# Filler matmuls on the tensor engine around the last layer's transposes, router logits and rank products

A Trainium2 kernel in raw Bass, reviewed for correctness before it was run.

## The reference

~~~python
import math
import jax, jax.numpy as jnp
from jax import lax
import numpy as np
D_MODEL = 1024
BATCH = 1
SEQ = 256
DEPTH = 2
N_MIXERS = 2
N_A_LAYERS = (DEPTH + 1) // 2
N_B_LAYERS = DEPTH // 2
S5_WIDTH = D_MODEL // 2
S5_GROUP = 16
S5_GROUPS = S5_WIDTH // S5_GROUP
S5_STATE = 64
DT_MIN = 0.001
DT_MAX = 0.1
SB_HEAD_DIM = 64
SB_HEADS = D_MODEL // SB_HEAD_DIM
Q_BLOCK = 128
D_FF = 7 * D_MODEL // 2
N_EXPERTS = 8
TOP_K = 2
NORM_EPS = 1e-6
kernel_name = "hybrid_s5_stickbreaking_moe_sandwich_adaln"
def rmsnorm(x, g):
    xf = x.astype(jnp.float32)
    xf = xf * lax.rsqrt(jnp.mean(xf * xf, axis=-1, keepdims=True) + NORM_EPS)
    return xf.astype(x.dtype) * g
def swiglu(h, w_gate_up, w_down):
    gate, up = jnp.split(h @ w_gate_up, 2, axis=-1)
    return (jax.nn.silu(gate) * up) @ w_down
def _complex_linear_combine(left, right):
    a1r, a1i, b1r, b1i = left
    a2r, a2i, b2r, b2i = right
    return (a2r * a1r - a2i * a1i,
            a2r * a1i + a2i * a1r,
            a2r * b1r - a2i * b1i + b2r,
            a2r * b1i + a2i * b1r + b2i)
def s5_mixer(h, w_in, lam_re, lam_im, b_re, b_im, c_re, c_im, d_skip, log_step, w_out):
    bsz, seq, _ = h.shape
    f32 = jnp.float32
    lam_re, lam_im = lam_re.astype(f32), lam_im.astype(f32)
    b_re, b_im = b_re.astype(f32), b_im.astype(f32)
    c_re, c_im = c_re.astype(f32), c_im.astype(f32)
    u = (h @ w_in).astype(f32).reshape(bsz, seq, S5_GROUPS, S5_GROUP)
    step = jnp.exp(log_step.astype(f32))[:, None]
    mag = jnp.exp(lam_re * step)
    lb_re = mag * jnp.cos(lam_im * step)
    lb_im = mag * jnp.sin(lam_im * step)
    den = lam_re * lam_re + lam_im * lam_im
    coef_re = ((lb_re - 1.0) * lam_re + lb_im * lam_im) / den
    coef_im = (lb_im * lam_re - (lb_re - 1.0) * lam_im) / den
    bb_re = coef_re[..., None] * b_re - coef_im[..., None] * b_im
    bb_im = coef_re[..., None] * b_im + coef_im[..., None] * b_re
    bu_re = jnp.einsum("blgh,gph->blgp", u, bb_re)
    bu_im = jnp.einsum("blgh,gph->blgp", u, bb_im)
    a_re = jnp.broadcast_to(lb_re, (1, seq) + lb_re.shape)
    a_im = jnp.broadcast_to(lb_im, (1, seq) + lb_im.shape)
    _, _, s_re, s_im = lax.associative_scan(
        _complex_linear_combine, (a_re, a_im, bu_re, bu_im), axis=1)
    y = (jnp.einsum("blgp,ghp->blgh", s_re, c_re)
         - jnp.einsum("blgp,ghp->blgh", s_im, c_im)
         + d_skip.astype(f32) * u)
    y = jax.nn.gelu(y.reshape(bsz, seq, S5_WIDTH)).astype(h.dtype)
    val, gate = jnp.split(y @ w_out, 2, axis=-1)
    return val * jax.nn.sigmoid(gate)
def stick_breaking_attention(h, w_qkv, w_out):
    bsz, seq, _ = h.shape
    qkv = (h @ w_qkv).reshape(bsz, seq, 3, SB_HEADS, SB_HEAD_DIM)
    q = jnp.transpose(qkv[:, :, 0], (0, 2, 1, 3))
    k = jnp.transpose(qkv[:, :, 1], (0, 2, 1, 3))
    v = jnp.transpose(qkv[:, :, 2], (0, 2, 1, 3))
    scale = 1.0 / math.sqrt(SB_HEAD_DIM)
    out_blocks = []
    for blk in range(seq // Q_BLOCK):
        t0 = blk * Q_BLOCK
        n_keys = t0 + Q_BLOCK
        z = jnp.einsum("bhqd,bhkd->bhqk", q[:, :, t0:n_keys],
                       k[:, :, :n_keys]).astype(jnp.float32) * scale
        t_pos = t0 + jnp.arange(Q_BLOCK)[:, None]
        s_pos = jnp.arange(n_keys)[None, :]
        strict = s_pos < t_pos
        log_keep = jnp.where(strict, jax.nn.log_sigmoid(-z), 0.0)
        log_keep_after = lax.cumsum(log_keep, axis=3, reverse=True) - log_keep
        weight = jnp.where(strict, jnp.exp(jax.nn.log_sigmoid(z) + log_keep_after), 0.0)
        out_blocks.append(jnp.einsum("bhqk,bhkd->bhqd", weight.astype(v.dtype),
                                     v[:, :, :n_keys]))
    o = jnp.concatenate(out_blocks, axis=2)
    o = jnp.transpose(o, (0, 2, 1, 3)).reshape(bsz, seq, D_MODEL)
    return o @ w_out
def moe_swiglu(h, w_router, b_router, w_gate_up, w_down):
    bsz, seq, d = h.shape
    tok = h.reshape(bsz * seq, d)
    logits = (tok @ w_router).astype(jnp.float32) + b_router.astype(jnp.float32)
    probs = jax.nn.softmax(logits, axis=-1)
    top_p, top_i = lax.top_k(probs, TOP_K)
    top_p = top_p / jnp.sum(top_p, axis=-1, keepdims=True)
    gates = jnp.sum(jax.nn.one_hot(top_i, N_EXPERTS, dtype=jnp.float32)
                    * top_p[..., None], axis=1)
    out = jnp.zeros_like(tok)
    for e in range(N_EXPERTS):
        out = out + gates[:, e:e + 1].astype(tok.dtype) * swiglu(tok, w_gate_up[e], w_down[e])
    return out.reshape(bsz, seq, d)
def setup_inputs(seed: int = 0) -> dict:
    key = jax.random.key(seed)
    ks = jax.random.split(key, 24)
    f32 = jnp.float32
    def nrm(k, shape, std):
        return std * jax.random.normal(k, shape, f32)
    d, w, g, p, hh = D_MODEL, S5_WIDTH, S5_GROUPS, S5_STATE, S5_GROUP
    return {
        "x": nrm(ks[0], (BATCH, SEQ, d), 1.0),
        "c": nrm(ks[1], (BATCH, d), 1.0),
        "ada_w": nrm(ks[2], (DEPTH, d, 6 * d), d ** -0.5),
        "ada_b": nrm(ks[3], (DEPTH, 6 * d), 0.02),
        "norm_g": 1.0 + nrm(ks[4], (DEPTH, 4, d), 0.02),
        "s5_w_in": nrm(ks[5], (N_A_LAYERS, d, w), d ** -0.5),
        "s5_lambda_re": -0.5 + nrm(ks[6], (N_A_LAYERS, g, p), 0.01),
        "s5_lambda_im": math.pi * jnp.arange(p, dtype=f32) + nrm(ks[7], (N_A_LAYERS, g, p), 0.01),
        "s5_b_re": nrm(ks[8], (N_A_LAYERS, g, p, hh), (2.0 * hh) ** -0.5),
        "s5_b_im": nrm(ks[9], (N_A_LAYERS, g, p, hh), (2.0 * hh) ** -0.5),
        "s5_c_re": nrm(ks[10], (N_A_LAYERS, g, hh, p), 0.5 ** 0.5),
        "s5_c_im": nrm(ks[11], (N_A_LAYERS, g, hh, p), 0.5 ** 0.5),
        "s5_d": nrm(ks[12], (N_A_LAYERS, g, hh), 1.0),
        "s5_log_step": jax.random.uniform(ks[13], (N_A_LAYERS, g), f32,
                                          math.log(DT_MIN), math.log(DT_MAX)),
        "s5_w_out": nrm(ks[14], (N_A_LAYERS, w, 2 * d), w ** -0.5),
        "sb_w_qkv": nrm(ks[15], (N_B_LAYERS, d, 3 * d), d ** -0.5),
        "sb_w_out": nrm(ks[16], (N_B_LAYERS, d, d), d ** -0.5),
        "ffn_w_gate_up": nrm(ks[17], (N_A_LAYERS, d, 2 * D_FF), d ** -0.5),
        "ffn_w_down": nrm(ks[18], (N_A_LAYERS, D_FF, d), D_FF ** -0.5),
        "moe_w_router": nrm(ks[19], (N_B_LAYERS, d, N_EXPERTS), d ** -0.5),
        "moe_b_router": nrm(ks[20], (N_B_LAYERS, N_EXPERTS), 0.01),
        "moe_w_gate_up": nrm(ks[21], (N_B_LAYERS, N_EXPERTS, d, 2 * D_FF), d ** -0.5),
        "moe_w_down": nrm(ks[22], (N_B_LAYERS, N_EXPERTS, D_FF, d), D_FF ** -0.5),
    }
def reference(x, c, ada_w, ada_b, norm_g, s5_w_in, s5_lambda_re, s5_lambda_im,
              s5_b_re, s5_b_im, s5_c_re, s5_c_im, s5_d, s5_log_step, s5_w_out,
              sb_w_qkv, sb_w_out, ffn_w_gate_up, ffn_w_down,
              moe_w_router, moe_b_router, moe_w_gate_up, moe_w_down):
    c_act = jax.nn.silu(c)
    for i in range(DEPTH):
        j = i // N_MIXERS
        mod = (c_act @ ada_w[i] + ada_b[i])[:, None, :]
        shift_m, scale_m, gate_m, shift_f, scale_f, gate_f = jnp.split(mod, 6, axis=-1)
        h = rmsnorm(x, norm_g[i, 0]) * (1.0 + scale_m) + shift_m
        if i % N_MIXERS == 0:
            y = s5_mixer(h, s5_w_in[j], s5_lambda_re[j], s5_lambda_im[j], s5_b_re[j],
                         s5_b_im[j], s5_c_re[j], s5_c_im[j], s5_d[j], s5_log_step[j],
                         s5_w_out[j])
        else:
            y = stick_breaking_attention(h, sb_w_qkv[j], sb_w_out[j])
        x = x + gate_m * rmsnorm(y, norm_g[i, 1])
        h = rmsnorm(x, norm_g[i, 2]) * (1.0 + scale_f) + shift_f
        if i % 2 == 0:
            y = swiglu(h, ffn_w_gate_up[j], ffn_w_down[j])
        else:
            y = moe_swiglu(h, moe_w_router[j], moe_b_router[j], moe_w_gate_up[j], moe_w_down[j])
        x = x + gate_f * rmsnorm(y, norm_g[i, 3])
    return x
_drawn_inputs = setup_inputs
def setup_inputs(seed=0):
    import zlib
    import numpy as np
    out = dict(_drawn_inputs(seed))
    spreads = {}
    factors = {}
    for name, (base, spread) in spreads.items():
        noise = np.random.default_rng([zlib.crc32(name.encode()), seed]).standard_normal(out[name].shape)
        drawn = base * np.exp(spread * noise) if base else spread * noise
        out[name] = __import__('jax').numpy.asarray(drawn.astype(out[name].dtype))
    for name, factor in factors.items():
        out[name] = (out[name] * factor).astype(out[name].dtype)
    return out
~~~

## The kernel before

This version passed the check below.

Parts that the change does not touch are left out, as marked.

~~~python
import math
from contextlib import ExitStack
import concourse.bass as bass
from concourse import mybir
F32 = mybir.dt.float32
F32R = mybir.dt.float32r
I32 = mybir.dt.int32
U32 = mybir.dt.uint32
ALU = mybir.AluOpType
ACT = mybir.ActivationFunctionType
AX = mybir.AxisListType
P = 128
D = 1024
KD = D // P
SEQ = 256
TT = SEQ // P
W5 = D // 2
NBLK = W5 // P
HG = 16
NS = 64
TPB = 4
NT = NBLK * TPB
HEADS = 16
DH = 64
FF = 7 * D // 2
FB = FF // 512
NE = 8
EPS = 1e-6
ROOT_D = 32.0
assert ROOT_D ** 2 == D
MODS = 12
RING = 7
GRAN = 4096
ARENA = 13580
MAGIC = 12582912.0
TWO_PI = 2 * math.pi
SIN_SCALE = TWO_PI * (1 - 2e-7)
G_BANK, U_BANK, T_BANK, S_BANK, Y_BANK = 0, 1, 2, 3, 4
TAIL = 32
TAIL_GATE, TAIL_UP, TAIL_T = 0, 128, 256
PER_EXPERT = 3 * FB
PER_PAIR = 2 * PER_EXPERT
PAIRS = NE // 2
W2 = 64
BODY_ORDER = ((0, 1, 2, 3, 4), (0, 1, 2, 3, 4), (1, 0, 2, 3, 4), (2, 1, 0, 4, 3))
# ... lines 46 to 53 left out
PAIR_AT = {item: i for i, item in enumerate(pair_order())}
assert len(PAIR_AT) == PER_PAIR
AHEAD = 5
# ... lines 57 to 62 left out
ADA_PLACES = ((0, 1, 2, 3, 7, 8, 9, 10, 13, 14, 15, 16), (18, 19, 20, 21, 42, 43, 44, 45, 54, 55, 56, 57))
N_WIN = 4
WOUT_PLACES = (11, 12)
N_FFN0 = 17
N_FFN = 21
N_QKV = 46
N_SBOUT = 52
N_MOE = 58
# ... lines 71 to 74 left out
CHUNK = 4
NC = SEQ // CHUNK
# ... lines 77 to 81 left out
def program(nc, x, c, ada_w, ada_b, norm_g, s5_w_in, s5_lambda_re, s5_lambda_im, s5_b_re, s5_b_im,
# ... lines 83 to 85 left out
    with ctx:
        def sb(name, shape, dt=F32):
            return ctx.enter_context(nc.sbuf_tensor(name, shape, dt))
        def sem(name):
            return ctx.enter_context(nc.semaphore(name))
        ps = ctx.enter_context(nc.psum_tensor("ps", [P, 8, 512], F32))
        x_sb = sb("x_sb", [P, TT, D])
        hn = sb("hn", [P, TT, D])
        ident = sb("ident", [P, P])
        ones = sb("ones", [P, P])
        tri = sb("tri", [P, 2 * P])
# ... lines 97 to 111 left out
        with ExitStack() as first:
            ring, hT, gg, junk, tbuf, arena = (first.enter_context(nc.sbuf_tensor(name, shape, F32)) for name, shape in (
                ("ring", [P, RING, GRAN]), ("hT", [P, KD, SEQ]), ("gg", [P, D]), ("junk", [P, D]), ("tbuf", [P, D]),
                ("arena", [P, ARENA])))
        with ExitStack() as second:
            def sb2(name, shape):
                return second.enter_context(nc.sbuf_tensor(name, shape, F32))
# ... lines 119 to 123 left out
        with ExitStack() as third:
            def sb3(name, shape):
                return third.enter_context(nc.sbuf_tensor(name, shape, F32))
# ... lines 127 to 163 left out
        wv = ring[:, RING - 1, :].rearrange("p (i t n) -> p i t n", i=2, t=NT)
        state = [hn[:, i, :].rearrange("p (t c) -> p t c", t=NT) for i in range(2)]
        yT = hT[:, 0:NBLK, :]
        u_raw = hn[:, 0, :].rearrange("p (b j c) -> p b j c", b=NBLK, j=CHUNK)
        yg = cosT
        lags = tbuf[:, 0:896].rearrange("p (b k h) -> p b k h", b=NBLK, k=2 * CHUNK - 1)
        skips = tbuf[:, 896:1024].rearrange("p (b h) -> p b h", b=NBLK)
        same = rows[:, 512:544]
        TOEP_BANKS = (2, 3, 2, 3)
# ... lines 173 to 272 left out
        C_C, C_LRE, C_LIM, C_LS, C_D, C_G = 0, 8, 24, 40, 56, 60
        (STEP, XM, THETA, KTURN, TURN, COST, SIN1, COS1, MAG, DEN, FHI, FLO,
         T0, T1, T2, T3, MAG2, MAG4) = range(18)
        LR, LI, QR, QI, TA, TB = range(18, 42, 4)
        MODS_OF = ((0, 0), (0, 6), (1, 0), (1, 6))
# ... lines 278 to 454 left out
        def _(pool):
            count = [0]
            def link(ins):
                count[0] += 1
                ins.then_inc(pool_step, 1)
                pool.wait_ge(pool_step, count[0])
            link(pool.memset(ones[:, :], 1.0))
            pool.affine_select(out=ident[:, :], in_=ones[:, :], compare_op=ALU.is_equal, fill=0.0, base=0,
                               pattern=[[-1, P]], channel_multiplier=1).then_inc(consts_done, 1)
            pool.affine_select(out=incl[:, :], in_=ones[:, :], compare_op=ALU.is_ge, fill=0.0, base=0,
# ... lines 465 to 517 left out
        def _(act):
# ... lines 519 to 534 left out
            def pre_stats(s):
                for tt in range(TT):
                    if s == 0:
                        act.wait_ge(x_in, 16)
                    else:
                        act.wait_ge(x_new, 2 * (s - 1) + tt + 1)
                    act.activation(hn[:, tt, :], x_sb[:, tt, :], ACT.Square,
                                   accum_out=stat[:, tt:tt + 1]).then_inc(ss_done, 1)
            def hT_evict(s, parts=(0, 1, 4, 5)):
# ... lines 544 to 614 left out
            for a in range(0, P, 32):
                act.activation(same[a:a + 32, :], ident[a:a + 32, a:a + 32], ACT.Copy).then_inc(same_done, 1)
            act.wait_ge(ct_ps, 1)
            for i in range(2):
# ... lines 619 to 668 left out
            act.wait_ge(glu_done, 4)
            y_stats(0, lambda tt: hn[:, tt, :])
            ada_part(4)
            pre_stats(1)
# ... lines 673 to 1044 left out
        def _(dve):
            count = [0]
            def link(ins):
                count[0] += 1
                ins.then_inc(dve_step, 1)
                dve.wait_ge(dve_step, count[0])
            def step(ins):
                count[0] += 1
                ins.then_inc(dve_step, 1)
            def stt(o, a, s, b, op0, op1):
# ... lines 1055 to 1069 left out
            def to_hT(s):
                for tt in range(TT):
                    dve.wait_ge(rs_done, 2 * s + tt + 1)
                    dve.tensor_scalar(hn[:, tt, :], x_sb[:, tt, :], stat[:, 8 + tt:9 + tt], ROOT_D, ALU.mult, ALU.mult
                                      ).then_inc(xn_done, 1)
            def hT_evict(s):
# ... lines 1076 to 1081 left out
            def gate_diag(s):
# ... lines 1083 to 1091 left out
                dve.tensor_tensor(tbuf[:, :].rearrange("p (k n) -> p k n", k=KD),
                                  ident[:, :].unsqueeze(1).to_broadcast([P, KD, P]),
                                  gate_c[:, s, :].unsqueeze(2).to_broadcast([P, KD, P]), ALU.mult
                                  ).then_inc(diag_done, 1)
# ... lines 1096 to 1118 left out
            def angles():
# ... lines 1120 to 1135 left out
                stt(magT, steps[:, 0:NC].unsqueeze(1).to_broadcast([P, NT, NC]), 0.0,
                    pcol(MAG4).unsqueeze(2).to_broadcast([P, NT, NC]), ALU.is_gt, ALU.mult).then_inc(dve_step, 1)
                count[0] += 1
            wide = lambda buffer: buffer[:, :].rearrange("p (t d h) -> p t d h", t=NT, d=CHUNK)
            def by_power(i):
# ... lines 1141 to 1143 left out
            def complex_blocks(dst, done, powers, terms, ops):
                for i in range(2):
# ... lines 1146 to 1148 left out
                    for g in range(2):
# ... lines 1150 to 1153 left out
                        else:
                            ins.then_inc(done, 1)
                    dve.wait_ge(dve_step, count[0])
                    dve.wait_ge(done, i + 1)
            dve.wait_ge(params_in, 16 * 13)
# ... lines 1159 to 1233 left out
            for h in range(2):
# ... lines 1235 to 1245 left out
                dve.tensor_tensor(p3, v_re, si, ALU.mult).then_inc(rot_done, 1)
                dve.wait_ge(dve_step, count[0])
                step(dve.tensor_tensor(z_re, p0, p1, ALU.add))
                dve.wait_ge(rot_done, h + 1)
                link(dve.tensor_tensor(z_im, p2, p3, ALU.subtract))
                for z in (z_re, z_im):
                    flat = [x.rearrange("p t c -> p (t c)") for x in (z, magT[:, a, :])]
                    ins = dve.tensor_tensor_scan(flat[0], flat[1], flat[0], 0.0, ALU.mult, ALU.add)
                    step(ins)
                dve.wait_ge(dve_step, count[0])
                step(dve.tensor_tensor(p0, z_re, co, ALU.mult))
                step(dve.tensor_tensor(p1, z_im, si, ALU.mult))
# ... lines 1258 to 1274 left out
            for i in range(4):
                tt, n = divmod(i, 2)
                dve.wait_ge(sig_done, i + 1)
                dve.tensor_tensor(hn[:, tt, 512 * n:512 * n + 512], ps[:, 2 * i, :],
                                  junk[:, 512 * (i % 2):512 * (i % 2) + 512], ALU.mult).then_inc(glu_done, 1)
            dve.wait_ge(glu_done, 4)
            residual(0, lambda tt: hn[:, tt, :])
            to_hT(1)
            def a_rest(q, ch):
# ... lines 1284 to 1396 left out
            dve.max(rt[:, 0, 16:24], rt[:, 0, 0:8]).then_inc(dve_step, 1)
            count[0] += 1
            link(dve.max(rt[:, 1, 16:24], rt[:, 1, 0:8]))
            dve.tensor_tensor(rt[:, :, 80:81], rt[:, :, 17:18], rt[:, :, 16:17], ALU.subtract).then_inc(lmax_done, 1)
            dve.max_index(rt[:, 0, 24:32].bitcast(U32), rt[:, 0, 16:24], rt[:, 0, 0:8]).then_inc(dve_step, 1)
            count[0] += 1
            link(dve.max_index(rt[:, 1, 24:32].bitcast(U32), rt[:, 1, 16:24], rt[:, 1, 0:8]))
            link(dve.tensor_copy(rt[:, :, 86:88], rt[:, :, 24:26].bitcast(U32)))
# ... lines 1405 to 1791 left out
        def _(pe):
            def columns(dst, src, n):
                return pe.transpose(dst, src, ident[0:n, 0:n])
            pe.wait_ge(consts_done, 5)
            pe.wait_ge(cols_ready, 1)
# ... lines 1797 to 1827 left out
            def transpose_x(s):
                for tt in range(TT):
                    pe.wait_ge(xn_done, 2 * s + tt + 1)
                    for k in range(KD):
                        ins = pe.transpose(ps[:, Y_BANK + k // 2, 256 * (k % 2) + P * tt:256 * (k % 2) + P * tt + P],
                                           hn[:, tt, P * k:P * k + P], ident[:, :])
                        if tt and k % 2:
                            ins.then_inc(hT_ps, 1)
# ... lines 1836 to 1844 left out
            for i in range(2):
                for b in range(NBLK):
                    for g in range(2):
                        ins = pe.matmul(ps[NS * g:NS * g + NS, 2 + i, P * b:P * b + P], c_raw[:, i, b, :], ident[:, :],
                                        start=True, stop=True, tile_position=(0, NS * g))
            ins.then_inc(ct_ps, 1)
# ... lines 1851 to 1858 left out
            for m in range(8):
# ... lines 1860 to 1862 left out
                for t in range(TPB):
                    ins = pe.transpose(ps[:, 2 + m % 2, P * t:P * t + P],
                                       bs[:, i, TPB * q + t, :, :].rearrange("p d h -> p (d h)"), ident[:, :])
                ins.then_inc(bt_ps, 1)
            wait_hT(0)
# ... lines 1868 to 1875 left out
            for h in range(2):
                pe.wait_ge(ur_done, h + 1)
                dst = ps[:, 6 + h, :].rearrange("p (b t c) -> p b t c", b=2, t=TPB)
                for t in range(TPB):
                    for d in range(CHUNK):
                        ins = pe.matmul(dst[32 * d:32 * d + 32, :, t, :], ident[:, 32 * t:32 * t + 32],
                                        u_raw[:, 2 * h:2 * h + 2, CHUNK - 1 - d, :], start=True, stop=True,
                                        tile_position=(0, 32 * d))
# ... lines 1884 to 1893 left out
            def responses():
                pe.wait_ge(resp_done, 5)
                for b in range(NBLK):
                    for i in range(2):
                        for t in range(TPB):
# ... lines 1899 to 1901 left out
                            if (b, i, t) == (0, 0, 0):
                                ins.then_inc(used[RING - 1], 1)
                    ins = pe.matmul(ps[:, 3, P * b:P * b + 32], ident[:, :], skips[:, b, :], start=False, stop=True)
                ins.then_inc(lags_ps, 1)
            def phases(lo, hi):
                pe.wait_ge(lags_done, 1)
                above(pe, toep_done, lo)
                for t in range(lo, hi):
                    for d in range(CHUNK):
                        ins = pe.matmul(ps[32 * d:32 * d + 32, TOEP_BANKS[t], :], ident[:, 32 * t:32 * t + 32],
                                        lags[:, :, d:d + CHUNK, :].rearrange("p b k h -> p b (k h)"),
                                        start=True, stop=True, tile_position=(0, 32 * d))
# ... lines 1914 to 1927 left out
            def output_rows(h):
# ... lines 1929 to 1931 left out
                for j in range(CHUNK):
                    for t in range(TPB):
                        ins = pe.matmul(dst[32 * t:32 * t + 32, :, j, :], ident[:, 32 * j:32 * j + 32], src[:, :, t, :],
                                        start=True, stop=True, tile_position=(0, 32 * t))
                ins.then_inc(yp_ps, 1)
# ... lines 1937 to 1998 left out
            def ff_turn(q, ch, bank):
                for j in range(4):
                    ins = pe.transpose(ps[:, bank, P * j:P * j + P], a_ff[:, ch, P * j:P * j + P], ident[:, :])
                ins.then_inc(tr_done, 1)
            def ff_down(f):
# ... lines 2004 to 2009 left out
                    for j in range(4):
                        w = ff_weights(g, j, D)
                        for h in range(2):
                            ins = split_product(ps[:, Y_BANK + 2 * ch + h, :], (aT_hi[:, ch, j, :], aT_lo[:, ch, j, :]),
                                                [x[:, 512 * h:512 * h + 512] for x in w],
                                                f == 0 and j == 0, f == FB - 1 and j == 3)
                ins.then_inc(used[(ff_place(g)) % RING], 1)
            for f in range(FB):
                g = gate_at(f)
                if f:
                    pe.wait_ge(act_done, 2 * f)
                    ff_turn(2 * f - 2, 1, T_BANK)
                    pe.wait_ge(silu_done, 2 * f - 1)
                ff_in(g, G_BANK, 1).then_inc(gate1_done, 1)
                if f == 0:
                    ada_fold(7)
                if f:
                    ff_turn(2 * f - 1, 0, U_BANK)
                    pe.wait_ge(silu_done, 2 * f)
                ff_in(g, S_BANK, 0).then_inc(used[(ff_place(g)) % RING], 1)
                above(pe, aT_done, 4 * f)
                if f == 0:
                    pe.wait_ge(mod_out, 8)
                ff_in(g + 1, U_BANK, 1).then_inc(up1_done, 1)
                ff_in(g + 1, T_BANK, 0).then_inc(used[(ff_place(g + 1)) % RING], 1)
                if f:
                    ff_down(f - 1)
            pe.wait_ge(act_done, 2 * FB)
            ff_turn(2 * FB - 2, 1, T_BANK)
            ff_turn(2 * FB - 1, 0, U_BANK)
            ff_down(FB - 1)
            pe.wait_ge(gg_done, 2)
            ada(8)
            ada(9)
            transpose_x(2)
            ada_fold(8)
            ada_fold(9)
            wait_hT(2)
            def q_weights(h):
                pe.wait_ge(q_wlo, h)
                return [w.rearrange("p (k n) -> p k n", n=512) for w in (half_q(h), low_q(h))]
            def q_read(ins, n, half):
                ins.then_inc(used[(N_QKV + n) % RING] if half else q_half, 1)
            for r in range(4):
                wait_landed(pe, N_QKV + r)
                above(pe, qk_done, r - 1)
                if r == 1:
                    pe.wait_ge(gg_done, 2)
                    pe.wait_ge(mod_out, 10)
                base = 0 if r % 2 else Y_BANK
                for half in range(2):
                    if r + half:
                        hi, low = q_weights(2 * r + half)
                        pe.wait_ge(q_xlo, 1 if r == 0 else 2)
                    for j in range(4):
                        for i in range(KD // 2):
                            k = KD // 2 * half + i
                            dst, cols_j = ps[:, base + j, 0:256], slice(P * j, P * j + P)
                            if r + half:
                                ins = split_product(dst, (hi[:, i, cols_j], low[:, i, cols_j]),
                                                    (x_hi[:, k, :], x_lo[:, k, :]), k == 0, k == KD - 1)
                            else:
                                ins = pe.matmul(dst, gran8(N_QKV)[:, k, cols_j], hT[:, k, :], start=k == 0, stop=False)
                    if r + half:
                        q_read(ins, r, half)
                    else:
                        ins.then_inc(plain_done, 1)
            for r in range(2):
                pe.wait_ge(qk_done, 3)
                for half in range(2):
                    hi, low = q_weights(8 + 2 * r + half)
                    for tt in range(TT):
                        for i in range(KD // 2):
                            k = KD // 2 * half + i
                            t = slice(P * tt, P * tt + P)
                            ins = split_product(ps[:, Y_BANK + 2 * tt + r, :], (x_hi[:, k, t], x_lo[:, k, t]),
                                                (hi[:, i, :], low[:, i, :]), k == 0, k == KD - 1)
                    q_read(ins, 4 + r, half)
            def scores(h):
                b = h % 2
                pe.wait_ge(qk_done, 4)
                if h >= 2:
                    pe.wait_ge(zcopy_done, h - 1)
                    pe.wait_ge(zsize_done, h - 1)
                for g in range(2):
                    r = slice(DH * g, DH * g + DH)
                    pe.matmul(ps[:, 2 * b + g, 0:256], kT[r, h, 0:P], qT[r, h, :], start=True, stop=True)
                    ins = pe.matmul(ps[:, 2 * b + g, 256:384], kT[r, h, P:SEQ], qT[r, h, P:SEQ], start=True, stop=True)
                ins.then_inc(z_ps, 1)
            def suffix(h):
                b = h % 2
                pe.wait_ge(spm_done, h + 1)
                if h:
                    pe.wait_ge(arg_done, h)
                else:
                    pe.wait_ge(v_out, 4)
                for g in range(2):
                    z = z_p[:, b, g]
                    pe.matmul(ps[:, 4 + g, 0:256], incl[:, :], z[:, 0:256], start=True, stop=False)
                    pe.matmul(ps[:, 4 + g, P:256], ones[:, :], z[:, 256:384], start=False, stop=True)
                    ins = pe.matmul(ps[:, 4 + g, 256:384], incl[:, :], z[:, 256:384], start=True, stop=True)
                ins.then_inc(sfx_ps, 1)
            def values(h):
                b = h % 2
                pe.wait_ge(w_done, 2 * h + 2)
                above(pe, o_done, h - 1)
                for g in range(2):
                    hd = slice(DH * (2 * h + g), DH * (2 * h + g) + DH)
                    o = ps[DH * g:DH * g + DH, 6 + b, :]
                    pe.matmul(o[:, 0:256], v_sb[:, 0, hd], z_w[:, h % 3, g, 0:256], start=True, stop=False)
                    ins = pe.matmul(o[:, P:256], v_sb[:, 1, hd], z_w[:, h % 3, g, 256:384], start=False, stop=True)
                ins.then_inc(o_ps, 1)
            for h in range(HEADS // 2 + 2):
                if h < HEADS // 2:
                    scores(h)
                if 1 <= h <= HEADS // 2:
                    suffix(h - 1)
                if h >= 2:
                    values(h - 2)
            pe.wait_ge(o_done, HEADS // 2)
            for r in range(2):
                n = N_SBOUT + r
                wait_landed(pe, n)
                for tt in range(TT):
                    for k in range(KD):
                        ins = pe.matmul(ps[:, Y_BANK + 2 * tt + r, :], oT[:, k, P * tt:P * tt + P], gran8(n)[:, k, :],
                                        start=k == 0, stop=k == KD - 1)
                    if r == 0 and tt == 0:
                        gate_row(2)
                ins.then_inc(used[n % RING], 1)
            ada(10)
            ada(11)
            ada_fold(10)
            transpose_x(3)
            ada_fold(11)
            wait_hT(3)
            pe.wait_ge(router_in, 32)
            pe.wait_ge(gg_done, 3)
            for tt in range(TT):
                lg = ps[:, S_BANK, 8 * tt:8 * tt + 8]
                for k in range(KD):
                    pe.matmul(lg, tokens(k, tt), wr_sb[:, k, :], start=k == 0, stop=False)
                ins = pe.matmul(lg, ones[0:1, :], br_sb[:, :], start=False, stop=True)
            ins.then_inc(lg_ps, 1)
            def gather(e, skipped=False):
                pe.wait_ge(onehot_done, 2 * e + 2)
                for k in range(KD):
                    for tt in range(TT):
                        ins = pe.matmul(ps[:, G_BANK + k // 4, P * (k % 4):P * (k % 4) + P], hn[:, tt, P * k:P * k + P],
                                        g1[:, tt, 0:P], start=tt == 0, stop=tt == TT - 1)
                        if skipped and k == 0 and tt == 0:
                            ins.then_inc(xe1_ps, 1)
                    if k % 4 == 3:
                        ins.then_inc(xe_ps, 1)
                for k in range(KD):
                    for tt in range(TT):
                        ins = pe.matmul(ps[:, S_BANK, TAIL * k:TAIL * k + TAIL], hn[:, tt, P * k:P * k + P],
                                        g1[:, tt, P:P + TAIL], start=tt == 0, stop=tt == TT - 1)
                ins.then_inc(xe_ps, 1)
            def scatter(e, channels=2):
                pe.wait_ge(ysb_act, e + 1)
                pe.wait_ge(ysb_dve, e + 1)
                pe.wait_ge(st_done, e + 1)
                for i in range(4):
                    tt, h = divmod(i, 2)
                    for ch in range(channels):
                        ins = pe.matmul(ps[:, Y_BANK + i, :], scT[:, ch, P * tt:P * tt + P],
                                        ysb[:, ch, 512 * h:512 * h + 512], start=ch == 0, stop=ch == channels - 1)
                    ins.then_inc(sc_ps, 1)
            pe.wait_ge(sel_done, 1)
            chosen = [rt[:, tt, 48:56] for tt in range(TT)]
            rank = lambda i: ps[:, S_BANK, 16 + 8 * i:24 + 8 * i]
            pe.matmul(rank(0), strict[:, :], chosen[0], start=True, stop=True)
            pe.matmul(rank(1), ones[:, :], chosen[0], start=True, stop=False)
            pe.matmul(rank(1), strict[:, :], chosen[1], start=False, stop=True)
            pe.matmul(rank(2), ones[:, :], chosen[0], start=True, stop=False)
            pe.matmul(rank(2), ones[:, :], chosen[1], start=False, stop=True).then_inc(rank_ps, 1)
            pe.wait_ge(onehot_done, 2)
            for k in range(KD):
                for tt in range(TT):
                    ins = pe.matmul(gathered(k), hn[:, tt, P * k:P * k + P], g1[:, tt, 0:P + TAIL],
                                    start=tt == 0, stop=tt == TT - 1)
                if k in (2, 5, 7):
                    ins.then_inc(xe_ps, 1)
            pe.wait_ge(route_done, 1)
            def next_gather(e, skipped):
                pe.wait_ge(onehot_done, 2 * e + 2)
                for k in range(KD):
                    for tt in range(TT):
                        ins = pe.matmul(gathered(k), hn[:, tt, P * k:P * k + P], g1[:, tt, 0:P + TAIL],
                                        start=tt == 0, stop=tt == TT - 1)
                    if k == 0 and skipped:
                        ins.then_inc(t_gate, FB)
                    if k == 1 and skipped:
                        ins.then_inc(t_up, FB)
                    if k == 2 and skipped:
                        ins.then_inc(t_down, FB)
                    if k == 3 and skipped:
                        ins.then_inc(t_tr, FB)
                    if k == 4 and skipped == 2:
                        ins.then_inc(h0_read, PER_EXPERT)
                ins.then_inc(xe_ps, 3)
            def gather_second(p):
                pe.wait_ge(onehot2_done, 2 * p + 2)
                pe.wait_ge(st_done, 2 * p + 3)
                for k in range(KD):
                    for tt in range(TT):
                        ins = pe.matmul(ps[:, T_BANK, W2 * k:W2 * k + W2], hn[:, tt, P * k:P * k + P], g2[:, tt, :],
                                        start=tt == 0, stop=tt == TT - 1)
                ins.then_inc(xe2_ps, 1)
            def pair_weights(p):
                pe.wait_ge(weighted_done, 2 * p + 2)
                for i in range(2):
                    for tt in range(TT):
                        ins = pe.transpose(ps[:, U_BANK, 256 * i + P * tt:256 * i + P * tt + P],
                                           gw2[:, tt, P * i:P * i + P], ident[:, :])
                ins.then_inc(st_ps, 1)
                for tt in range(TT):
                    ins = pe.transpose(ps[:, T_BANK, P * tt:P * tt + P], gw2[:, tt, 2 * P:3 * P], ident[:, :])
                ins.then_inc(st_ps, 1)
            def scattered(i):
                tt, h = divmod(i, 2)
                return ps[:, Y_BANK + i, :], slice(P * tt, P * tt + P), h
            def scatter_first(p):
                pe.wait_ge(first_act, p + 1)
                pe.wait_ge(first_dve, p + 1)
                for i in range(3):
                    dst, tokens_t, h = scattered(i)
                    pe.matmul(dst, scT[:, 0, tokens_t], ysb4[:, h, :], start=True, stop=False)
            def scatter_pair(p):
                pe.wait_ge(ysb_act, p + 2)
                pe.wait_ge(ysb_dve, p + 2)
                for i in range(4):
                    dst, tokens_t, h = scattered(i)
                    if i == 3:
                        pe.matmul(dst, scT[:, 0, tokens_t], ysb4[:, h, :], start=True, stop=False)
                    pe.matmul(dst, (scT2 if h else scT[:, 1, :])[:, tokens_t], ysb4[:, 2 + h, :], start=False, stop=True
                              ).then_inc(sc_ps, 1)
            def shared(dst, x, weights, width):
                shares, cols = P // width, 4 * width
                for k in range(KD):
                    for r in range(shares):
                        ins = pe.matmul(dst[width * r:width * r + width, 0:cols], x[:, k, 0:width],
                                        weights[:, k, cols * r:cols * r + cols], start=k == 0, stop=k == KD - 1,
                                        tile_position=(0, width * r))
                return ins
            def shared_down(bank, a, weights, width, first, last, upper):
                shares = P // width
                step_j = shares // 2
                for i in range(4 // step_j):
                    for r in range(shares):
                        h, j = r // step_j ^ upper, step_j * i + r % step_j
                        ins = pe.matmul(ps[width * r:width * r + width, bank, :], a[:, j, 0:width],
                                        weights[:, j, 512 * h:512 * h + 512], start=first and i == 0,
                                        stop=last and i == 4 // step_j - 1, tile_position=(0, width * r))
                return ins
            def turn_light(bank, a, width):
                for c in range(4 * width // P):
                    ins = pe.transpose(ps[:, bank, P * c:P * c + P], a[:, P * c:P * c + P], ident[:, :])
                return ins
            def second_in(p, what, b, width):
                n = pair_place(what, b)
                wait_landed2(pe, p, what, b)
                if what == "bu":
                    pe.wait_ge(n_silu, p * FB + b + 1)
                elif b:
                    pe.wait_ge(n_aT, p * FB + b)
                else:
                    pe.wait_ge(xe2_done, p + 1)
                at = 4 * W2 if what == "bu" else 0
                shared(ps[:, T_BANK, at:at + 4 * W2], xe2, gran8(n), width).then_inc(used[n % RING], 1)
            def second_turn(p, b, width):
                pe.wait_ge(n_act, p * FB + b + 1)
                turn_light(T_BANK, sg2, width).then_inc(n_tr, 1)
            def second_down(p, b, width):
                n = pair_place("bd", b)
                wait_landed2(pe, p, "bd", b)
                pe.wait_ge(n_aT, p * FB + b + 1)
                shared_down(Y_BANK + 3, aT2, gran4(n), width, b == 0, b == FB - 1, 1).then_inc(used[n % RING], 1)
            def pair_end(p, width, skipped):
                second_in(p, "bg", FB - 1, width)
                if p + 1 < PAIRS:
                    next_gather(p + 1, skipped)
                else:
                    pe.wait_ge(m_aT, PAIRS * FB)
                    gate_row(3)
                second_in(p, "bu", FB - 1, width)
                second_down(p, FB - 2, width)
                scatter_first(p)
                second_turn(p, FB - 1, width)
                second_down(p, FB - 1, width)
                scatter_pair(p)
            def pair_wide(p, tail, width):
                place = lambda r: dict(tile_position=(0, TAIL * r))
                def tail_in(what, f, at, done):
                    if not tail or f == FB:
                        return
                    n = pair_place(what, f)
                    wait_landed2(pe, p, what, f)
                    if at == TAIL_UP:
                        pe.wait_ge(t_silu, p * FB + f + 1)
                    elif f:
                        pe.wait_ge(t_aT, p * FB + f)
                    shared(ps[:, S_BANK, at:at + P], xt, gran8(n), TAIL).then_inc(done, 1)
                def tail_turn(f):
                    if tail:
                        pe.wait_ge(t_act, p * FB + f + 1)
                        pe.transpose(ps[:, S_BANK, TAIL_T:TAIL_T + P], sgt, ident[:, :]).then_inc(t_tr, 1)
                def tail_down(f):
                    if not tail:
# ... lines 2320 to 2352 left out
                def main_turn(f):
                    pe.wait_ge(m_act, p * FB + f + 1)
                    for c in range(4):
                        ins = pe.transpose(ps[:, G_BANK, P * c:P * c + P], sg[:, P * c:P * c + P], ident[:, :])
                    ins.then_inc(m_tr, 1)
                def main_down(f):
# ... lines 2359 to 2440 left out
            with pe.If(code >= 8 ** PAIRS):
                pe.transpose(ps[:, T_BANK, 0:P], ident[:, :], ident[:, :]).then_inc(sc_ps, 4 * PAIRS + 4)
                for p in range(PAIRS):
                    pair_by_kind(pe, "pe", p, pair_kind(code, p), lambda tail, width: pair_wide(p, tail, width), lambda: pair_light(p))
            with pe.Else():
                scatter(0, 1)
                with nc.Fori(0, NE, engines=[pe.engine], hint_back_edge=True) as e:
                    tails, split, by_kind = expert_counts(pe, e)
                    moe_turn = lambda g: e * (PER_EXPERT // RING) + (N_MOE + g) // RING
                    def scatter_weights():
                        pe.wait_ge(weighted_done, 2 * e + 2)
                        for ch in range(2):
                            for tt in range(TT):
                                ins = pe.transpose(ps[:, T_BANK, 256 * ch + P * tt:256 * ch + P * tt + P],
                                                   gw[:, tt, P * ch:P * ch + P], ident[:, :])
                        ins.then_inc(st_ps, 1)
                    def narrow(passes):
# ... lines 2458 to 2460 left out
                        if len(passes) == 2:
                            for k in range(KD):
                                for tt in range(TT):
                                    ins = pe.matmul(ps[:, G_BANK + k // 4, P * (k % 4):P * (k % 4) + P],
                                                    hn[:, tt, P * k:P * k + P], g1[:, tt, P:2 * P],
                                                    start=tt == 0, stop=tt == TT - 1)
                            ins.then_inc(xe1_ps, 1)
# ... lines 2468 to 2495 left out
                        def turn_item(f, ch, width):
# ... lines 2497 to 2511 left out
                            for c in range(4 * width // P):
                                ins = pe.transpose(ps[:, T_BANK, P * c:P * c + P], a[:, P * c:P * c + P], ident[:, :])
                            ins.then_inc(t_tr if ch else m_tr, 1)
                        def down_product(f, ch, width):
# ... lines 2516 to 2544 left out
                    def whole(tail):
# ... lines 2546 to 2615 left out
                        def turn_main(f):
# ... lines 2617 to 2621 left out
                            for c in range(4):
                                ins = pe.transpose(ps[:, T_BANK, P * c:P * c + P], a_sb[:, P * c:P * c + P], ident[:, :])
                            ins.then_inc(m_tr, 1)
                        def turn_tail(f):
                            pe.wait_ge(t_act, tails + f + 1)
                            pe.transpose(ps[:, S_BANK, TAIL_T:TAIL_T + P], at_sb, ident[:, :]).then_inc(t_tr, 1)
                        work = {}
                        for f in range(FB):
# ... lines 2630 to 2656 left out
_INS = ["x", "c", "ada_w", "ada_b", "norm_g", "s5_w_in", "s5_lambda_re", "s5_lambda_im", "s5_b_re", "s5_b_im",
        "s5_c_re", "s5_c_im", "s5_d", "s5_log_step", "s5_w_out", "sb_w_qkv", "sb_w_out", "ffn_w_gate_up",
        "ffn_w_down", "moe_w_router", "moe_b_router", "moe_w_gate_up", "moe_w_down"]
def kernel(**inputs):
# ... lines 2661 to 2665 left out
    for name in _INS:
        a = np.ascontiguousarray(inputs[name])
        arrays[f"in_{name}_dram"] = a
        args.append(nc.dram_tensor(f"in_{name}_dram", a.shape, mybir.dt.from_np(a.dtype), kind="ExternalInput").ap())
    args.append(nc.dram_tensor("out_dram", (1, SEQ, D), F32, kind="ExternalOutput").ap())
# ... lines 2671 to 2674 left out
~~~

## The change

The tensor engine idles before the MoE while other engines evacuate the transposed activations, run the router's selection and build the one-hot matrices. The change adds a helper, `keep_clock(count)`, that issues full-width matmuls of `ident` against `hn[:, 0, 0:512]` into one PSUM bank whose result is never used. Two such matmuls go before each of three waits: the wait for `hT`, the wait for `sel_done` and the wait for `onehot_done`. This keeps the array active so that the gather and the expert matmuls start at the full clock.

~~~diff
--- before.py
+++ after.py
@@ -2136,13 +2136,17 @@
                                         start=k == 0, stop=k == KD - 1)
                     if r == 0 and tt == 0:
                         gate_row(2)
                 ins.then_inc(used[n % RING], 1)
+            def keep_clock(count):
+                for _ in range(count):
+                    pe.matmul(ps[:, Y_BANK + 3, :], ident[:, :], hn[:, 0, 0:512], start=True, stop=True)
             ada(10)
             ada(11)
             ada_fold(10)
             transpose_x(3)
             ada_fold(11)
+            keep_clock(2)
             wait_hT(3)
             pe.wait_ge(router_in, 32)
             pe.wait_ge(gg_done, 3)
             for tt in range(TT):
@@ -2175,16 +2179,18 @@
                     for ch in range(channels):
                         ins = pe.matmul(ps[:, Y_BANK + i, :], scT[:, ch, P * tt:P * tt + P],
                                         ysb[:, ch, 512 * h:512 * h + 512], start=ch == 0, stop=ch == channels - 1)
                     ins.then_inc(sc_ps, 1)
+            keep_clock(2)
             pe.wait_ge(sel_done, 1)
             chosen = [rt[:, tt, 48:56] for tt in range(TT)]
             rank = lambda i: ps[:, S_BANK, 16 + 8 * i:24 + 8 * i]
             pe.matmul(rank(0), strict[:, :], chosen[0], start=True, stop=True)
             pe.matmul(rank(1), ones[:, :], chosen[0], start=True, stop=False)
             pe.matmul(rank(1), strict[:, :], chosen[1], start=False, stop=True)
             pe.matmul(rank(2), ones[:, :], chosen[0], start=True, stop=False)
             pe.matmul(rank(2), ones[:, :], chosen[1], start=False, stop=True).then_inc(rank_ps, 1)
+            keep_clock(2)
             pe.wait_ge(onehot_done, 2)
             for k in range(KD):
                 for tt in range(TT):
                     ins = pe.matmul(gathered(k), hn[:, tt, P * k:P * k + P], g1[:, tt, 0:P + TAIL],
~~~

## The check

The check is the build for the chip, then a run in the instruction-level simulator with its race detector on. The run must end, and the outputs must be finite and agree with the reference within bounds. The ways it can end:

A. it passes
B. a data race: two accesses to the same memory (SBUF, PSUM or DRAM) that nothing orders, a PSUM bank conflict among them
C. a semaphore race: a wait that different increments can meet, or an increment or clear that is not ordered with a wait and can change what the wait sees
D. deadlock or hang: instructions wait on each other for ever, whether the build finds the cycle, the simulator stops, or the run times out
E. NaN or inf turns up in an output or on the way
F. wrong values: finite, but they differ from the reference by more than the check allows
G. a read of memory that was never written or still holds another tile's data, or an access out of bounds
H. the build refuses the kernel: no space, an operand or instruction that the hardware rules do not allow, or a check of the builder such as low-precision accumulation
I. the chip stops the program with an error

## The review, before the run

The change adds six matmuls and no semaphore. Each reads `ident` and `hn[:, 0, 0:512]` and overwrites all of `ps[:, Y_BANK + 3, :]`, which is bank 7. The question is who else holds bank 7 or writes `hn` at each call.

**First call, between `ada_fold(11)` and `wait_hT(3)`.**
- `transpose_x(3)` has just written `ps[:, Y_BANK + k // 2, 256 * (k % 2) + P * tt:...]`. For k = 6 and 7 that is bank 4 + 3 = 7, columns 0 to 511 over both values of `tt`. The bank is full of live data.
- The readers are the `hT_evict(s)` routines on the vector and scalar engines. The scalar default is `parts=(0, 1, 4, 5)`, so parts 6 and 7 most likely fall to the vector engine.
- An evictor may start once `hT_ps` counts the transposes. Its completion reaches the tensor engine only through `wait_hT(3)`.
- `keep_clock(2)` stands before that wait. In program order it runs right after the small fold, and it replaces the transposes of channels 768 to 1023 with a copy of `hn[:, 0, 0:512]`.
- Elsewhere the order is respected. After `transpose_x(2)` the code calls `wait_hT(2)` before the QKV products write `base = Y_BANK`.

**Could `ada_fold(11)` supply the missing order?** Its body is not shown.
- It must wait for the evicted row of mod 11. `ada_part` appears on the scalar engine, before `pre_stats` in the visible case.
- That wait says nothing about the vector engine having read bank 7.
- The fold's own output seems to live in the low banks. `mod_out, 8` is awaited just before `ff_in(g + 1, U_BANK, 1)`, and `mod_out, 10` before the QKV pass with base 0. The fold therefore has no evident reason to wait for banks 4 to 7.

The tensor write and the evictor's read of bank 7 therefore appear unordered. They share a bank and all quadrants. The Trainium skill's PSUM page says such an overlap is not arbitrated and raises a collision error. The race detector should report the pair first. If it did not, `hT` parts 6 and 7 could hold wrong tokens, spoiling the router logits.

**Second call, before `pe.wait_ge(sel_done, 1)`.** `wait_hT(3)` has passed, so the evictions of bank 7 are done. Logits go to `S_BANK`, bank 3. Safe.

**Third call, before `pe.wait_ge(onehot_done, 2)`.** Ranks sit in `S_BANK`. Later users of bank 7 are written by the same in-order engine. Safe.

**Source `hn`.**
- The vector engine writes it in `to_hT(3)`, and the transposes wait for `xn_done` at `2 * s + tt + 1`, so it is written before the first call.
- The gathers read the same `hn` later as token data, so it should stay unchanged. The reads look ordered and initialised.

**Earlier contents of bank 7.** The attention output for tt = 1, r = 1 was in bank 7. The residual consumes it before `xn_done`, so the transposes were already safe there.

**Accumulation.** `start=True, stop=True` clears the bank's written bits. No accumulation group is open in bank 7 at any of the three places.

**Shapes and dtypes.** The operands are [128,128] and [128,512] fp32, and the output is 512 fp32, one bank exactly. `ident` against fp32 data is already used in matmuls elsewhere. The build should accept it.

**Counts and hangs.** No increments or waits are added, so no semaphore total changes and no cycle forms.

**Numerics.** The filler results are finite and never meant to be read.

The place that deserves the least trust is the first `keep_clock(2)`, ahead of `wait_hT(3)`. It would be safe only if the hidden `ada_fold(11)` or an unusual eviction order covers bank 7.

A 0.13, B 0.77, C 0.01, D 0.01, E 0.01, F 0.05, G 0.01, H 0.005, I 0.005

Forecast: B

## The result

The version failed with a data race.

~~~text
PsumBankConflict: PSUM bank conflict (core 0): DVE READ(ps) and the earlier PE WRITE(ps) both use PSUM bank 7, partitions 0-31, and nothing orders them: the earlier instruction is PE instruction #2293 and engine DVE is only synchronized with PE instructions through #2287. Two engines may not access one 2048-byte PSUM bank within the same 32-partition quadrant at the same time, reads included and whether or not their bytes overlap (here partitions 0-127 on PE and 0-127 on DVE): the bank is one single-ported RAM per partition and the hardware does not arbitrate. On trn2 the NEFF runs to completion and NRT reports TRAINIUM_NC_ERROR_TYPE_PSUM_COLLISION (NRT_EXEC_COMPLETED_WITH_ERR, code 1004), a colliding read can return corrupted data and a colliding Activation or DVE write is mostly dropped; measured for every pairing of a PE write, an Activation read or write and a DVE read or write in one block, clean across quadrants and across banks. Order the two with a semaphore wait, or put them on different banks. (neuron-cc's scheduler fences such pairs, in a pass concourse does not run; Tile serializes the accesses to each PSUM bank.)
Prior Instruction I-16237 :  PE Matmult out=[dt.float32@ps_set+3584:[[4096, 128], [1, 512]]] in=[dt.float32@hn_set:[[2048, 128], [1, 512]], dt.float32@ident_set:[[128, 128], [1, 128]]] start_tensor_calc=True stop_tensor_calc=True tile_size=(128, 128) tile_position=(0, 0) 
Current Instruction I-7781 : DVE TensorScalarPtr wait:S[hT_ps]>=16 out=[dt.float32@hT_set+1536:[[2048, 128], [1, 256]]] in=[dt.float32@ps_set+3584:[[4096, 128], [1, 256]], dt.float32@scale_c_set+30:[[32, 128], [1, 1]], dt.float32@modc_set+78:[[96, 128], [1, 1]]] op0=AluOpType.mult reverse0=False op1=AluOpType.add reverse1=False apply_transpose=False is_tensor_scalar_addr=False is_scalar_tensor_tensor=False is_tensor_tensor_scan=False negate_second_output=False  update:S[hT_dve]++1
~~~

## The repair

A later version passed the same check. Against the failing version:

~~~diff
--- before.py
+++ after.py
@@ -2133,19 +2133,19 @@
                 for tt in range(TT):
                     for k in range(KD):
                         ins = pe.matmul(ps[:, Y_BANK + 2 * tt + r, :], oT[:, k, P * tt:P * tt + P], gran8(n)[:, k, :],
                                         start=k == 0, stop=k == KD - 1)
                     if r == 0 and tt == 0:
                         gate_row(2)
                 ins.then_inc(used[n % RING], 1)
             def keep_clock(count):
                 for _ in range(count):
-                    pe.matmul(ps[:, Y_BANK + 3, :], ident[:, :], hn[:, 0, 0:512], start=True, stop=True)
+                    pe.matmul(ps[:, T_BANK, :], ident[:, :], hn[:, 0, 0:512], start=True, stop=True)
             ada(10)
             ada(11)
             ada_fold(10)
             transpose_x(3)
             ada_fold(11)
             keep_clock(2)
             wait_hT(3)
             pe.wait_ge(router_in, 32)
             pe.wait_ge(gg_done, 3)
~~~

## Why

The fault is the first `keep_clock(2)`, placed between `ada_fold(11)` and `wait_hT(3)`, together with the helper's destination `ps[:, Y_BANK + 3, :]`. `Y_BANK` is 4, so that is bank 7.

`transpose_x(3)` has just filled that bank. It writes `ps[:, Y_BANK + k // 2, 256 * (k % 2) + P * tt:...]`. For k = 6 and k = 7 the bank is 4 + 3 = 7, with k = 6 in columns 0 to 255 and k = 7 in columns 256 to 511. These columns wait to be evicted into `hT`.

The report names the reader.
- The DVE instruction waits for `S[hT_ps]>=16`. `transpose_x` increments `hT_ps` when `tt and k % 2`, which is four times per call. Calls 0 to 3 give 16, so the wait is met by the k = 7, tt = 1 transpose of `transpose_x(3)`.
- Its input is `ps_set+3584`, and 3584 = 7 × 512, which is bank 7. It reads 256 columns and writes `hT_set+1536`, with 1536 = 6 × 256. It is the eviction of part 6.

The order of events follows.
1. The last transposes complete and `hT_ps` reaches 16, which releases the DVE eviction.
2. The tensor engine does not wait for that eviction. It goes on through `ada_fold(11)` to the filler matmuls, which write all 512 columns of bank 7.
3. `wait_hT(3)`, the next visible place where the tensor engine waits for these evictions, comes after the fillers.

The DVE wait covers the transposes but no later tensor instruction. The tool says so: DVE is synchronized with PE through #2287, and the conflicting write is #2293. The prior instruction reads `hn_set` over 512 columns and `ident_set` over 128, which is the filler's shape. Nothing in the other direction makes the filler wait for the read, and `ada_fold(11)` evidently supplies no such order.

The run recorded the filler as the earlier of the two. In that order the eviction of part 6, which reads columns 0 to 255 of the bank, would read `hn[:, 0, 0:256]`, not the transposed tokens. The run stopped at the conflict, so no wrong output is shown.

The repair changes one line: the destination becomes `ps[:, T_BANK, :]`, which is bank 2. `transpose_x(3)` uses banks 4 to 7 only, so the filler no longer touches a bank whose transposes are waiting to be evicted. The call keeps its place before `wait_hT(3)`. This cures the fault, since the shared bank and the overwrite are both gone.

The same line also moves the second and third calls. Both stand after `wait_hT(3)`, so by the code they had no part in this conflict. The other lines of the helper and the calls themselves are unchanged.

Moving the first call behind `wait_hT(3)` should also remove this conflict, at the cost of leaving that wait unfilled; not run.

The evidence does not settle which of the two fillers is #2293, what `ada_fold(11)` waits for in detail, or whether the other two calls would have passed on bank 7. That bank 2 is free at all three calls rests on the repaired version passing, because the bodies of `ada`, `ada_fold` and `gathered` are left out above.

## On a chip

It can fail there too. The PSUM page of the Trainium skill says that a tensor write and a vector access in one bank and quadrant at the same time are not arbitrated, raise a collision error and can corrupt the read. By the code, even without overlap in time, a filler that lands before the eviction replaces the data for `hT` part 6; how the two fall in time on a chip is not shown.

## The review in hindsight

The review was right in letter and in place. The deciding step was to work out the bank that `transpose_x(3)` leaves full: "For k = 6 and 7 that is bank 4 + 3 = 7". It then noted that the eviction's completion "reaches the tensor engine only through `wait_hT(3)`", while the call "stands before that wait". It also asked whether `ada_fold(11)` could supply the order and gave a reason why not, and the report bears out that it does not.

It guessed that parts 6 and 7 "most likely fall to the vector engine" from the scalar default `parts=(0, 1, 4, 5)`. The report confirms this for part 6.

It did not count `hT_ps`. Four increments per call over four calls (the first two calls are left out above) give 16, the threshold in the report, so that count covers the transposes and nothing after them. The forecast did not depend on that.

## What to carry to other kernels

When filler work is added to an idle stretch of the tensor engine, its output needs a PSUM bank too. Before choosing the bank, list which banks other engines are still evacuating at that exact place, because the idle time is often the time in which they are being read.

A semaphore that tells a reader its data is ready does not tell the writer that the reader has finished. Any new write placed before a wait of the writer that covers that reader's completion, directly or through another engine, must go to a bank, or at least a 32-partition quadrant of it, that the reader does not use.
